# A change to a kernel

A Trainium2 kernel in Tile. Each change is traced through the code before it is run; then its result is given, and at the end why.

## The inputs

From the reference program:

~~~python
D_MODEL = 1024
BATCH = 1
SEQ = 256
DEPTH = 1
CHUNK = 64
D_MIX = 2 * D_MODEL
SSD_WIDTH = D_MIX // 2
SSD_HEAD_DIM = 64
SSD_HEADS = SSD_WIDTH // SSD_HEAD_DIM
SSD_GROUPS = 2
SSD_HPG = SSD_HEADS // SSD_GROUPS
SSD_STATE = 128
SSD_CONV = 4
SSD_CONV_CH = SSD_WIDTH + 2 * SSD_GROUPS * SSD_STATE
SC_WIDTH = D_MIX - SSD_WIDTH
SC_GROUP_DIM = 64
SC_GROUPS = SC_WIDTH // SC_GROUP_DIM
SC_CONV = 3
IN_COLS = SSD_WIDTH + SSD_CONV_CH + SSD_HEADS + 3 * SC_WIDTH
N_EXPERT_GROUPS = 4
EXPERTS_PER_GROUP = 8
N_EXPERTS = N_EXPERT_GROUPS * EXPERTS_PER_GROUP
TOP_K_IN_GROUP = 2
D_FF_EXPERT = D_MODEL // 2
EXPERT_BLOCK = 128
EPS = 1e-6
D_MIX_2 = D_MODEL
D_LRU = D_MIX_2 // 2
LRU_BLOCKS = 8
LRU_BLOCK = D_LRU // LRU_BLOCKS
CONV_WIDTH = 4
LRU_C = 8.0
GLA_HEADS = 4
GLA_DV = (D_MIX_2 - D_LRU) // GLA_HEADS
GLA_DK = GLA_DV // 2
GLA_K = GLA_HEADS * GLA_DK
GLA_V = GLA_HEADS * GLA_DV
GATE_RANK = 16
GATE_TAU = 16.0
D_FF = ((8 * D_MODEL // 3 + 255) // 256) * 256
def setup_inputs(seed=0):
    out = dict(first_inputs(seed))
    for name, value in second_inputs(seed + 1).items():
        if name != "x":
            out[name + "_2"] = value
    return out
def setup_inputs(seed=0):
    import zlib
    import numpy as np
    out = dict(_drawn_inputs(seed))
    spreads = {}
    factors = {'norm1_2': 2.931,
     'lru_ba_2': 42.729,
     'lru_bi_2': 33.63,
     'gla_b_alpha_2': 8.0,
     'gla_norm_2': 6.733,
     'norm2_2': 4.272,
     'final_norm_2': 7.755,
     'conv_b_2': 4.27}
    for name, (base, spread) in spreads.items():
        noise = np.random.default_rng([zlib.crc32(name.encode()), seed]).standard_normal(out[name].shape)
        drawn = base * np.exp(spread * noise) if base else spread * noise
        out[name] = __import__('jax').numpy.asarray(drawn.astype(out[name].dtype))
    for name, factor in factors.items():
        out[name] = (out[name] * factor).astype(out[name].dtype)
    return out
~~~

## The kernel

This version passes the check below. Parts that the changes do not touch are left out, as marked.

~~~python
from collections import deque
from contextlib import ExitStack
import concourse.bass as bass
import concourse.tile as tile
from concourse import mybir
from concourse._compat import with_exitstack
F32 = mybir.dt.float32
F32R = mybir.dt.float32r
I32 = mybir.dt.int32
BF16 = mybir.dt.bfloat16
AF = mybir.ActivationFunctionType
ALU = mybir.AluOpType
AX = mybir.AxisListType
PSUM = bass.MemoryType.PSUM
D = 1024
T = 256
# ... lines 17 to 28 left out
GAINS = 15
P2 = (4, 5, 6, 7, 8, 9, 10, 11, 12)
KT = 13
LATE = 1
PART = 6
# ... lines 34 to 39 stand in the diff
HTT = (250, 250, 251, 256)
NF = 22
MAGIC = float(0x5F3759DF)
LOG1P = (1.0, -0.4999990165233612, 0.3332996368408203, -0.24954134225845337, 0.1967593878507614,
         -0.15305590629577637, 0.10603651404380798, -0.056959498673677444, 0.01985144428908825,
# ... lines 45 to 54 left out
def kernel_body(ctx: ExitStack, tc: tile.TileContext, *aps, dbg=None, stage=9):
# ... lines 56 to 58 left out
    V, S, P, G = nc.vector, nc.scalar, nc.tensor, nc.gpsimd
# ... lines 60 to 62 left out
    const = ctx.enter_context(tc.tile_pool(name="const", bufs=1, reuse_waits="tile"))
# ... lines 64 to 68 left out
    pa = ctx.enter_context(ExitStack())
    work = pa.enter_context(tc.tile_pool(name="pa", bufs=1, reuse_waits="tile"))
    x_in = A["x"].rearrange("o (a p) d -> p (o a) d", p=128)
    h = big.tile([128, 2, D], F32, name="h")
# ... lines 73 to 78 left out
    iot = work.tile([128, 128], I32, name="iot")
    G.iota(iot, pattern=[[1, 128]], base=0, channel_multiplier=-1)
    ident = const.tile([128, 128], F32, name="ident")
    V.tensor_scalar(ident, iot, 0.0, None, op0=ALU.is_equal)
    identb = const.tile([128, 128], BF16, name="identb")
    V.tensor_scalar(identb, iot, 0.0, None, op0=ALU.is_equal)
    after = const.tile([128, 128], BF16, name="after")
# ... lines 86 to 89 left out
    V.tensor_scalar(strict, iot, 0.0, None, op0=ALU.is_gt)
    r1, r2 = Rows(), Rows()
    def gain_rows(nm, eng=None):
        t = big.tile([128, D], F32, name="gain", tag="gain", bufs=2)
        ap = A[nm]
        (eng or nc.sync).dma_start(t, bass.AP(tensor=ap.tensor, offset=ap.offset, ap=[[0, 128], [1, D]]))
# ... lines 96 to 139 left out
    def raw_rows(ap, k0, n=4):
        t = raw_tile([128, 4, D])
        nc.sync.dma_start(t[:, :n, :], wrows(ap, k0, n))
        return t
    rows1 = work.tile([128, 128], F32, name="rows1")
    rows2 = work.tile([128, 128], F32, name="rows2")
    S.activation(small.tile([128, 1], F32, name="one"), ones[:, 0:1], AF.Sqrt)
    gmr = work.tile([16, T], F32, name="gmr", tag="rr")[:8, :128]
    nc.scalar.dma_start(gmr, vec("norm_mix"))
    wdt = work.tile([128, 8, 16], F32, name="wdt")
# ... lines 150 to 154 left out
    alog = const.tile([128, 16], F32, name="alog")
    nc.gpsimd.dma_start(alog, bass.AP(tensor=A["a_log"].tensor, offset=A["a_log"].offset, ap=[[0, 128], [1, 16]]))
# ... lines 157 to 164 left out
    G.iota(wfirst, pattern=[[-1, NE]], base=NE, channel_multiplier=0, allow_small_or_imprecise_dtypes=True)
    slots = const.tile([128, 128], F32, name="slots")
    G.iota(slots, pattern=[[1, 128]], base=-FAR, channel_multiplier=0, allow_small_or_imprecise_dtypes=True)
# ... lines 168 to 179 left out
    def late_sel():
# ... lines 181 to 197 left out
    def rsqrt_of(v, y, tmp, steps=3):
        V.tensor_scalar(tmp.bitcast(I32), v.bitcast(I32), 1, None, op0=ALU.logical_shift_right)
        V.tensor_scalar(y.bitcast(I32), tmp.bitcast(I32), -1.0, MAGIC, op0=ALU.mult, op1=ALU.add)
        for _ in range(steps):
# ... lines 202 to 207 stand in the diff
        V.tensor_scalar(y.bitcast(I32), t.bitcast(I32), -1.0, MAGIC, op0=ALU.mult, op1=ALU.add)
        V.tensor_scalar(v, v, -0.5, None, op0=ALU.mult)
        for _ in range(3):
            for a in range(2):
# ... lines 212 to 214 left out
    def to_channels(src, tiles, hi, lo, quarters=((0, 0), (0, 1), (1, 0), (1, 1))):
        for a, n in quarters:
            pt = tiles(a, n)
            for kk in range(4):
                k = 4 * n + kk
                P.transpose(pt[:, kk, :], src[a][:, k * 128:(k + 1) * 128], ident)
            ks, ts = slice(4 * n, 4 * n + 4), slice(a * 128, (a + 1) * 128)
            S.activation(hi[:, ks, ts], pt, AF.Copy)
            V.tensor_tensor(lo[:, ks, ts], pt, hi[:, ks, ts].bitcast(F32), op=ALU.subtract)
# ... lines 224 to 229 left out
    def keep_warm(pool, n, tag="warm", bufs=1):
        p = pool.tile([128, 128], F32, name="warm", tag=tag, bufs=bufs)
        for _ in range(n):
            P.matmul(p, ones, ident, start=True, stop=True)
    def row_products(po, i, n, act, w, held, hold, order, done=None):
# ... lines 235 to 250 left out
        def tensor_tensor(self, *args, **kw):
            self.op = args, kw
# ... lines 253 to 255 left out
    def hilo(src, shape, bufs=4, parts=1):
# ... lines 257 to 261 left out
        for i in range(parts):
            r = slice(i * shape[0] // parts, (i + 1) * shape[0] // parts)
            S.activation(hv[:, r], src[:, r], AF.Copy)
        lo_on[0].tensor_tensor(lv, src, hv.bitcast(F32), op=ALU.subtract)
        return hv, lv
    def stacked(dst, src, n):
        S.activation(dst[:n], src, AF.Copy)
        V.tensor_tensor(dst[32:32 + n], src, dst[:n].bitcast(F32), op=ALU.subtract)
    def mm3(o, wh, wl, xh, xl, first, last):
        P.matmul(o, wh, xh, start=first, stop=False)
# ... lines 272 to 275 left out
    def at(i, f, *args):
        due.setdefault(i, []).append((f, args))
# ... lines 278 to 286 left out
    def run_units(units, ahead=2, ready=(), pool=lambda i: False):
        n = len(units)
        ready = list(ready)
        while len(ready) < min(ahead, n):
            ready.append(units[len(ready)][0]())
        prev = None
        for i in range(n):
            cur[0] = i
            lo_on[0] = G if pool(i + ahead) else V
            for f, args in pre.pop(i, []):
                f(*args)
            if len(ready) <= i + ahead < n:
                ready.append(units[i + ahead][0]())
            res = units[i][1](ready[i])
            ready[i] = None
            if prev:
                prev()
            for f, args in due.pop(i, []):
                f(*args)
            prev = (lambda f=units[i][2], r=res: f(r)) if units[i][2] else None
        lo_on[0] = V
        cur[0] = n
        if prev:
            prev()
        while due or pre:
            cur[0] = min([*due, *pre])
            for f, args in pre.pop(cur[0], []) + due.pop(cur[0], []):
                f(*args)
# ... lines 315 to 317 left out
    def softplus_parts(x, dst, u):
        S.activation(u, x, AF.Abs)
        S.activation(u, u, AF.Exp, scale=-1.0)
# ... lines 321 to 323 left out
        S.activation(dst, o, AF.Copy, scale=w(n - 1))
# ... lines 325 to 328 left out
    EW, EP = {}, {}
# ... lines 330 to 333 left out
    odd = [(0, "g"), (2, "u")]
    part = (PART, "g")
    for t in odd:
        eloads.remove(t)
    def load_parts(e, m, parts):
        src = (wg if m == "g" else wu)[e].rearrange("(k p) c -> p k c", p=128)
        for t, k0, n in parts:
            nc.sync.dma_start(t, src[:, k0:k0 + n, :])
            for i in range(0, n, 2):
                EP[e, (0 if m == "g" else 4) + (k0 + i) // 2] = t[:, i:i + 2, :]
    def load_expert():
        if eloads:
            e, m = eloads.popleft()
            t = EW[e, m] = raw_tile([128, 4, D] if m == "d" else [128, 8, 512])
            src = {"g": wg, "u": wu, "d": wd}[m][e].rearrange("(k p) c -> p k c", p=128)
            n = (4 if m == "d" else 8) // (4 if e == NE - 1 else 1)
            if (e, m) == part:
                nc.sync.dma_start(t[:, 2:, :], src[:, 2:, :])
                return
            for k in range(0, t.shape[1], n):
                nc.sync.dma_start(t[:, k:k + n, :], src[:, k:k + n, :])
# ... lines 355 to 385 left out
    def piece_split(e, j):
        src = EP[e, j] if (e, j) in EP else EW[e, "g" if j < 4 else "u"][:, 2 * (j % 4):2 * (j % 4) + 2, :]
        return hilo(src, (2, 512))
    wo = A["w_out"][0]
    psum_a = ExitStack()
    xs = work.tile([128, 8, T], F32, name="xs")
    sc = work.tile([128, 8, T], F32, name="sc", tag="sc")
    bc = work.tile([128, 4, T], F32, name="bc", tag="bc")
    rsb = work.tile([128, T], F32, name="rsb")
    R = {}
    pend = deque([("bc", 2048), ("xs0", 1024), ("xs1", 1536),
                  ("c0", 3600), ("v0", 4624), ("b0", 2576), ("c1", 4112), ("v1", 5136), ("b1", 3088),
                  ("z0", 0), ("z1", 512), (2, None), (3, None), (0, None), (1, None)])
    def load_next():
        if pend:
            nm, c0 = pend.popleft()
            R[nm] = raw_cols("w_in", c0, 4 if nm == "bc" else 1) if c0 is not None else raw_rows(wo, 4 * nm)
        else:
            load_expert()
    for i in range(RING):
        if i == 3:
            late_loads()
        load_next()
    with ExitStack() as pp:
        psp = pp.enter_context(tc.tile_pool(name="psA0", bufs=1, space=PSUM, reuse_waits="tile"))
        hnh = work.tile([128, 8, T], F32R, name="hnh", tag="hnh")
        hnl = work.tile([128, 8, T], F32R, name="hnl", tag="hnl")
        keep_warm(psp, W0)
        gm = cols1[:, c_nm:c_nm + 8]
        pt = psp.tile([128, 8], F32, name="gp", tag="gp")
        P.transpose(pt, gmr, ident[:8, :8])
        V.tensor_copy(gm, pt)
        early = []
        for i, (a, n) in enumerate(N_MAJOR):
            pt = psp.tile([128, 4, 128], F32, name="tp", tag="tp", bufs=4)
# ... lines 421 to 427 left out
            for kk in range(4):
                k = 4 * n + kk
                V.scalar_tensor_tensor(hnl[:, k, ts], pt[:, kk, :], gm[:, k:k + 1], hnh[:, k, ts].bitcast(F32),
                                       op0=ALU.mult, op1=ALU.subtract)
        for i in range(2):
            lo_on[0] = G if i else V
            early.append(hilo(R["bc"][:, :, i * 128:i * 128 + 128], (8, 128), parts=2))
        lo_on[0] = V
        keep_warm(psp, W1)
        junk = work.tile([128, 2, D], F32, name="xsq", tag="xdt")
        sq4, v, y = [small.tile([128, 2, 2], F32, name="sq4")] + [small.tile([128, 2], F32, name=n) for n in "vy"]
        for a, n, ns in HALF:
            if n:
                V.scalar_tensor_tensor(junk[:, a, ns], h[:, a, ns], 1.0, h[:, a, ns], op0=ALU.mult, op1=ALU.mult,
                                       accum_out=sq4[:, a, n:n + 1])
            else:
                S.activation(junk[:, a, ns], h[:, a, ns], AF.Square, accum_out=sq4[:, a, n:n + 1])
        V.tensor_tensor(v, sq4[:, :, 0], sq4[:, :, 1], op=ALU.add)
        V.tensor_scalar(v, v, 1.0 / D, EPS, op0=ALU.mult, op1=ALU.add)
# ... lines 447 to 450 left out
        V.tensor_tensor(t, y, y, op=ALU.mult)
        V.tensor_tensor(t, t, v, op=ALU.mult)
        V.scalar_tensor_tensor(y, t, 1.5, y, op0=ALU.add, op1=ALU.mult)
        dg = work.tile([128, 2, 128], F32, name="dg", tag="sq", bufs=2)
        across(y, dg)
    ps = psum_a.enter_context(tc.tile_pool(name="psA", bufs=1, space=PSUM, reuse_waits="tile"))
    sums = ps.tile([64, T], F32, name="sums")
    def scale_rows():
        p = ps.tile([128, T], F32, name="tp", tag="tp")
        P.matmul(p, ones, dg.rearrange("p a b -> p (a b)"), start=True, stop=True)
        S.activation(rsb, p, AF.Copy)
    def col_unit(src, c0, after, m=128, tag="mm", lo_last=False):
        def sp():
            return hilo(src()[:, :, c0:c0 + m], (8, m))
        def mm(w):
            o = ps.tile([128, T], F32, name="mm", tag=tag, bufs={"mm": 3, "op": 2, "pp": 2}.get(tag, 1))
            if lo_last:
                for k in range(8):
                    P.matmul(o[:m], w[0][:, k, :], hnh[:, k, :], start=(k == 0), stop=False)
                    P.matmul(o[:m], w[0][:, k, :], hnl[:, k, :], start=False, stop=False)
                for k in range(8):
                    P.matmul(o[:m], w[1][:, k, :], hnh[:, k, :], start=False, stop=(k == 7))
                return o
            for k in range(8):
                mm3(o[:m], w[0][:, k, :], w[1][:, k, :], hnh[:, k, :], hnl[:, k, :], k == 0, k == 7)
            return o
        return sp, mm, after
    def narrow(src):
        w = split.tile([128, 1024], F32R, name="hi", tag="hi", bufs=4)[:, :384].rearrange("p (k c) -> p k c", k=8)
        V.memset(w[:, :, 16:32].bitcast(F32), 0.0)
        S.activation(w[:, :, 0:16], src, AF.Copy)
        V.tensor_tensor(w[:, :, 32:48], src, w[:, :, 0:16].bitcast(F32), op=ALU.subtract)
        return w
    def narrow_unit(src, after, tag="mm"):
# ... lines 485 to 493 left out
        return (lambda: narrow(src())), mm, after
    dtx = work.tile([16, T], F32, name="dtx")
    ac = work.tile([16, T], F32, name="ac")
    ach = work.tile([64, T], F32R, name="ach")
    nega = work.tile([128, 16], F32, name="nega")
    tmaj = work.tile([128, 5, 16], F32, name="tmaj")
    ts32 = [work.tile([128, 2, 16], F32, name=f"ts{i}") for i in range(3)]
    V.memset(ach.bitcast(F32), 0.0)
    def turned(dst_shape, rows):
        n = rows.shape[0]
        pt = ps.tile(dst_shape, F32, name="tp", tag="tp")
# ... lines 505 to 507 left out
    def turned_back(tok, n):
        pt = ps.tile([16, T], F32, name="tp", tag="tp")
        for b in range(2):
            P.transpose(pt[:n, b * 128:(b + 1) * 128], tok[:, b, :n], ident)
        return pt
    def after_dt(o):
        S.activation(dtx, o[32:48], AF.Copy)
        V.tensor_tensor(dtx, dtx, o[:16], op=ALU.add)
        V.tensor_tensor(dtx, dtx, rsb[:16], op=ALU.mult)
        V.tensor_scalar(dtx, dtx, dtv[:, 0:1], None, op0=ALU.add)
    def dt_a():
        S.activation(nega, alog, AF.Exp)
        V.tensor_copy(ts32[0], turned([128, 2, 16], dtx))
        later(1, dt_b)
    def dt_b():
        softplus_parts(ts32[0], ts32[1], ts32[2])
        later(1, dt_c)
    def dt_c():
        V.scalar_tensor_tensor(tmaj[:, 0:2, :], ts32[0], 0.0, ts32[1], op0=ALU.max, op1=ALU.add)
        V.scalar_tensor_tensor(ts32[2], tmaj[:, 0:2, :], -1.0, nega[:, None, :].to_broadcast([128, 2, 16]),
                               op0=ALU.mult, op1=ALU.mult)
        later(1, dt_d)
    def dt_d():
        pt = turned_back(ts32[2], 16)
# ... lines 532 to 535 left out
    def dt_e():
        S.activation(ach[0:16, :], ac, AF.Copy)
        V.tensor_tensor(ach[32:48, :], ac, ach[0:16, :].bitcast(F32), op=ALU.subtract)
# ... lines 539 to 542 left out
    def turn_rows(rows, cols, r0, n):
        tr = ps.tile([128, 128], F32, name="tp", tag="tp")
        P.transpose(tr[:, :n], rows[r0:r0 + n, :], ident[r0:r0 + n, r0:r0 + n])
        V.tensor_copy(cols[:, r0:r0 + n], tr[:, :n])
    def after_xbc(dst, t):
        def f(o):
            x = work.tile([128, T], F32, name="cx", tag="sq", bufs=2)
            S.activation(x, o, AF.Copy)
            def scale():
                G.tensor_tensor(x, x, rsb, op=ALU.mult)
            def taps():
                acc = work.tile([128, T], F32, name="cacc", bufs=2)
                conv_taps(acc, x, lambda j: cols1[:, c_cw + 12 * j + t:c_cw + 12 * j + t + 1], 4)
                later(1, lambda: S.activation(dst, acc, AF.Silu, bias=cols1[:, c_cb + t:c_cb + t + 1]))
            at(2, scale) if cur[0] < 2 else scale()
            later(1, taps)
            if t == 11 or t in (3, 7):
                load_next()
        return f
    cb = work.tile([128, 2, 384], F32, name="cb")
    def do_cb(g):
        p = ps.tile([128, 384], F32, name="tp", tag="tp")
        P.matmul(p[:, 0:256], bc[:, g, 0:128], bc[:, 2 + g, :], start=True, stop=True)
        P.matmul(p[:, 256:384], bc[:, g, 128:256], bc[:, 2 + g, 128:256], start=True, stop=True)
        S.activation(cb[:, g, :], p, AF.Copy)
    xdt = {}
    def do_xdt(j):
        if j == 0:
            xdt["t"] = work.tile([128, 2, D], F32, name="xdt", tag="xdt")
        p = ps.tile([128, 2, 128], F32, name="tp", tag="tp")
        for b in range(2):
            P.transpose(p[:, b, :], xs[:, j, b * 128:(b + 1) * 128], ident)
        for b in range(2):
            V.tensor_tensor(xdt["t"][:, b, j * 128:(j + 1) * 128].rearrange("p (h c) -> p h c", h=2),
# ... lines 577 to 579 left out
    def do_decay(j):
        e = work.tile([128, 2, 384], F32, name="ed", bufs=2)
        for i in range(2):
            hd = 2 * j + i
            p = ps.tile([128, 384], F32, name="acb", tag="acb", bufs=2)
# ... lines 585 to 589 left out
            for b, r in enumerate((2, 4, 3)):
                s = slice(b * 128, (b + 1) * 128)
                S.activation(e[:, i, s], p[:, s], AF.Exp, bias=tmaj[:, r, hd:hd + 1])
# ... lines 593 to 595 left out
    def do_y(j):
        e = E.pop(j)
        p = ps.tile([128, T], F32, name="yp", tag="yp")
        for i in range(2):
            c = slice(j * 128 + i * 64, j * 128 + (i + 1) * 64)
            P.matmul(p[i * 64:(i + 1) * 64, :], xdt["t"][:, 0, c], e[:, i, 0:256], start=True, stop=False)
            P.matmul(p[i * 64:(i + 1) * 64, 128:256], xdt["t"][:, 1, c], e[:, i, 256:384], start=False, stop=True)
        V.scalar_tensor_tensor(xs[:, j, :], xs[:, j, :], dskip[:, j:j + 1], p, op0=ALU.mult, op1=ALU.add)
    def do_ysq(j):
        sq = work.tile([128, T], F32, name="sq", bufs=2)
        S.activation(sq, xs[:, j, :], AF.Square)
# ... lines 607 to 610 left out
                rows_rstd(sums[32:34, :], 2, 512, "ssd")
        later(1, sm)
    def after_z(j):
        def f(o):
            z = work.tile([128, T], F32, name="cacc", bufs=2)
# ... lines 616 to 622 stand in the diff
                load_next()
        return f
    sst = {}
    def rows_rstd(src, n, c, key):
        v = work.tile([16, T], F32, name="rr", tag="rr")
        sst[key] = hl = work.tile([64, T], F32R, name="hl", tag="hl")
        V.memset(hl.bitcast(F32), 0.0)
# ... lines 630 to 636 stand in the diff
        later(2, end)
    def do_ssd_scale(g):
        p = ps.tile([128, T], F32, name="tp", tag="tp")
        P.matmul(p, sel[:, g:g + 1].to_broadcast([64, 128]), sst["ssd"], start=True, stop=True)
        for j in range(4 * g, 4 * g + 4):
            V.scalar_tensor_tensor(xs[:, j, :], xs[:, j, :], cols1[:, c_ssdn + j:c_ssdn + j + 1], p,
                                   op0=ALU.mult, op1=ALU.mult)
    def make_selb():
        sst["selb"] = selb = work.tile([64, D], F32R, name="selb", tag="bc")
        G.tensor_copy(selb.rearrange("p (h c) -> p h c", h=16),
                      sel.bitcast(F32).unsqueeze(2).to_broadcast([64, 16, 64]))
    def do_sc_scale(j):
        p = ps.tile([128, 2, T], F32, name="acb", tag="acb", bufs=2)
        for i in range(2):
            P.matmul(p[:, i, :], sst["selb"][:, (j + i) * 128:(j + i + 1) * 128], sst["sc"], start=True, stop=True)
        for i in range(j, j + 2):
            V.scalar_tensor_tensor(sc[:, i, :], sc[:, i, :], cols1[:, c_scn + i:c_scn + i + 1], p[:, i - j, :],
                                   op0=ALU.mult, op1=ALU.mult)
    scc = {}
    def after_c(j):
        def f(o):
            if j % 4 == 0:
                scc["t"] = work.tile([128, 4, T], F32, name="scc", tag="scc")
            V.tensor_tensor(scc["t"][:, j % 4, :], o, rsb, op=ALU.mult)
# ... lines 661 to 663 left out
    def after_v(j):
        def f(o):
            u = scc["t"][:, j % 4, :]
            V.tensor_tensor(u, u, o, op=ALU.mult)
            G.tensor_tensor(u, u, rsb, op=ALU.mult)
            later(2, lambda: G.tensor_tensor(sc[:, j, :], sc[:, j, :], rsb, op=ALU.mult))
            later(1, conv_taps, sc[:, j, :], u,
# ... lines 671 to 674 left out
    def after_b(j):
        def f(o):
            V.tensor_tensor(sc[:, j, :], sc[:, j, :], o, op=ALU.mult)
# ... lines 678 to 681 left out
    def do_scsq(j):
        sq = work.tile([128, T], F32, name="sq", bufs=2)
        S.activation(sq, sc[:, j, :], AF.Square)
        def sm():
            P.matmul(sums[0:16, :], half[:, 14 - 2 * j:30 - 2 * j], sq, start=(j == 0), stop=(j == 7))
            if j == 7:
                rows_rstd(sums[0:16, :], 16, 64, "sc")
        later(1, sm)
    def src(nm):
        return lambda: R[nm]
    gains = []
    units = [col_unit(src("bc"), t * 128, after_xbc(bc[:, t, :], 8 + t), lo_last=(t < 2)) for t in range(4)]
    units.append(narrow_unit(lambda: wdt, after_dt))
    units += [col_unit(src(f"xs{t // 4}"), (t % 4) * 128, after_xbc(xs[:, t, :], t)) for t in range(8)]
    for hf in range(2):
        for nm, mk in (("c", after_c), ("v", after_v), ("b", after_b)):
            units += [col_unit(src(f"{nm}{hf}"), i * 128, mk(hf * 4 + i)) for i in range(4)]
    units += [col_unit(src(f"z{j // 4}"), (j % 4) * 128, after_z(j)) for j in range(8)]
    at_pre(2, scale_rows)
    at(2, turn_rows, rows1, cols1, 0, 60)
    at(4, late_sel)
    at(12, turn_rows, rows1, cols1, 64, r1.n - 64)
    at(13, turn_rows, rows2, cols2, 0, r2.n)
    at(15, lambda: G.tensor_tensor(wr, wr, cols2[:, c_nffn:c_nffn + 8].unsqueeze(2).to_broadcast([128, 8, 36]),
                                   op=ALU.mult))
    at(16, lambda: gains.append(gain_rows("norm_ffn")))
    at(7, do_cb, 0)
    at(8, do_cb, 1)
    at(14, dt_a)
    at(18, make_selb)
    for j in range(8):
        at(20 + j, do_xdt, j)
# ... lines 714 to 724 stand in the diff
        if g == 0:
            yhi[m] = work.tile([128, 8, T], F32R, name="yhi", tag=("hnh", "xdt")[m])
            if m == 0:
                lo = work.tile([128, 8, T], F32R, name="ylo", tag="hnl")
                ylo[0, 0], ylo[0, 1] = lo[:, 0:4, :], lo[:, 4:8, :]
        if m == 1:
            ylo[1, g] = work.tile([128, 4, T], F32R, name="ylo", tag=("scc", "bc")[g])
# ... lines 732 to 738 stand in the diff
        V.tensor_tensor(h[:, a, ns], h[:, a, ns], po[a, n], op=ALU.add)
        if a:
            for b in ROUTE[n]:
                early.append(piece_split(*b[1:])) if b[0] == "s" else route(*b)
    ROUTE = [[(0, 0), (0, 1)], [("s", 0, 2), (1, 0), (0,), (1, 1), (1,)]]
    ROUTED = {}
    def route(a, n=None):
        if not ROUTED:
            ROUTED["h"] = work.tile([128, 8, T], F32, name="hT", tag="xdt")
        hT = ROUTED["h"]
        if n is None:
            L = ROUTED[a] = ps.tile([128, 36], F32, name="L", tag="acb", bufs=2)
# ... lines 751 to 753 left out
        pt = ps.tile([128, 4, 128], F32, name="tp", tag=("mm", "tp", "mm", "yp")[2 * a + n], bufs=(3, 1, 3, 1)[2 * a + n])
# ... lines 755 to 761 left out
    def row_unit(k, i):
        def sp():
            return hilo(R[k // 4][:, k % 4:k % 4 + 1, :], (1, D))
        def mm(w):
            if i == 0:
                for a, n, tag, bufs in ((0, 0, "acb", 2), (0, 1, "acb", 2), (1, 0, "yp", 1), (1, 1, "mm", 3)):
                    po[a, n] = ps.tile([128, 512], F32, name="po", tag=tag, bufs=bufs)
            row_products(po, i, 16, (yhi[k // 8][:, k % 8, :], ylo[k // 8, k % 8 // 4][:, k % 4, :]), w, held, 2, A_MAJOR,
                         add_rows)
            if i % 4 == 3:
                load_next()
        return sp, mm, None
    korder = list(range(8, 16)) + list(range(8))
    units += [row_unit(k, i) for i, k in enumerate(korder)]
    at(46, lambda: load_parts(*odd[0], [(work.tile([128, 4, 512], F32, name="rawx", tag="sc"), 0, 4)]))
    at(53, lambda: load_parts(*odd[0], [(work.tile([128, 2, 512], F32, name="rawx", tag="scc"), 4, 2),
                                        (big.tile([128, 2, 512], F32, name="rawx", tag="gain", bufs=2), 6, 2)]))
    first, early = early, []
    for j in range(2):
        at(len(units) - 3 + j, lambda j=j: early.append(piece_split(0, j)))
    at(48, lambda: S.activation(small.tile([128, 1], F32, name="one"), ones[:, 0:1], AF.Sqrt))
    run_units(units, ready=first)
    ss = small.tile([128, 2], F32, name="ss")
    L = [ROUTED[a] for a in range(2)]
    keep_warm(ps, WARM, "tp")
    pa.close()
    dump("h1", h)
    if stage == 1:
        psum_a.close()
        return
# ... lines 792 to 802 left out
    xn = mo.tile([128, 2, D], F32, name="xnf")
    rkm = mo.tile([128, 2, NE], F32, name="rkm")
    gt = mo.tile([128, 2, NE], F32, name="gtd")
    cnti = mo.tile([1, NE], I32, name="cnti")
    cmax = mo.tile([1, 1], I32, name="cmax")
    mx_stack = ExitStack()
    mx = mx_stack.enter_context(tc.tile_pool(name="mx", bufs=1, reuse_waits="tile"))
    mr_stack = ExitStack()
    more_raw(mr_stack.enter_context(tc.tile_pool(name="mr", bufs=1, reuse_waits="tile")), 2)
    for _ in range(2):
        load_expert()
    XS = {}
    for a in range(2):
        G.tensor_tensor(xn[:, a, :], h[:, a, :], gains[0], op=ALU.mult)
    sq = mx.tile([128, D], F32, name="sq", tag="xse0")
    for a in range(2):
        S.activation(sq, h[:, a, :], AF.Square, accum_out=ss[:, a:a + 1])
    load_parts(*odd[1], [(mx.tile([128, 4, 512], F32, name="rawx", tag="xse1"), 0, 4)] +
               [(big.tile([128, 2, 512], F32, name="rawx", tag="gain", bufs=2), k, 2) for k in (4, 6)])
    load_parts(*part, [(mx.tile([128, 2, 512], F32, name="rawq"), 0, 2)])
    v, rs, t = [small.tile([128, 2], F32, name=n) for n in "vyt"]
    G.tensor_scalar(v, ss, 1.0 / D, EPS, op0=ALU.mult, op1=ALU.add)
    S.activation(t, v, AF.Sqrt)
    S.activation(small.tile([128, 1], F32, name="one"), ones[:, 0:1], AF.Exp)
# ... lines 827 to 830 left out
    def rstd():
        V.reciprocal(rs, t)
        G.tensor_tensor(t, rs, rs, op=ALU.mult)
        G.tensor_tensor(t, t, v, op=ALU.mult)
        G.tensor_scalar(t, t, -0.5, 1.5, op0=ALU.mult, op1=ALU.add)
        G.tensor_tensor(rs, rs, t, op=ALU.mult)
# ... lines 837 to 853 left out
    def rank():
# ... lines 855 to 857 left out
        keep_warm(ps, WARM2, "tp")
# ... lines 859 to 882 left out
    for a in range(2):
        V.tensor_tensor(ex[:, a, :], gl[a], mg[:, a, :].to_broadcast([128, 4]), op=ALU.subtract)
    V.tensor_tensor(d, m2, m1, op=ALU.subtract)
    for a in range(2):
        S.activation(ex[:, a, :], ex[:, a, :], AF.Exp, scale=rs[:, a:a + 1], accum_out=gw[:, a, :])
        S.activation(d[:, a, :], d[:, a, :], AF.Exp, scale=rs[:, a:a + 1])
    S.activation(small.tile([128, 1], F32, name="one"), ones[:, 0:1], AF.Silu)
# ... lines 890 to 895 left out
        V.tensor_scalar(g1, d, 1.0, None, op0=ALU.add)
        V.tensor_tensor(g1, g1, gw, op=ALU.mult)
        V.reciprocal(g1, g1)
        V.tensor_tensor(g2, g1, d, op=ALU.mult)
# ... lines 900 to 904 left out
    with ExitStack() as pp:
# ... lines 906 to 933 left out
        def gather(g, hf):
# ... lines 935 to 947 left out
            src = p.rearrange("p k (e c) -> p k e c", e=4)
# ... lines 949 to 1143 left out
        ps = pp.enter_context(tc.tile_pool(name="psE", bufs=1, space=PSUM, reuse_waits="tile"))
# ... lines 1145 to 1182 left out
        run_units([piece(e, j) for e in range(NE) for j in range(8)], ready=early, pool=lambda i: i in EPOOL)
# ... lines 1184 to 1189 left out
    with ExitStack() as pc:
        hnh, hnl = X2["hi"], X2["lo"]
        mix = ExitStack()
        mw = mix.enter_context(tc.tile_pool(name="mw", bufs=1, reuse_waits="tile"))
        rsb = mw.tile([128, T], F32, name="rsb")
# ... lines 1195 to 1215 left out
        ps = psm.enter_context(tc.tile_pool(name="psC", bufs=1, space=PSUM, reuse_waits="tile"))
# ... lines 1217 to 1243 left out
        def after_lx(t):
            def f(o):
# ... lines 1246 to 1250 left out
                def first():
# ... lines 1252 to 1263 left out
            p = ps.tile([128, 2, T], F32, name="tp", tag="tq")
# ... lines 1265 to 1307 left out
        def after_z(o):
            z1 = za[:16, 0, :]
            V.tensor_tensor(z1, o[32:48], rsb[32:48], op=ALU.mult)
            V.tensor_tensor(zs, o[:16], rsb[:16], op=ALU.mult)
            V.tensor_tensor(zs, zs, z1, op=ALU.add)
            later_pre(1, zf)
        def zf():
            Z["p"] = p = ps.tile([128, 2, T], F32, name="tp", tag="tp")
# ... lines 1316 to 1318 left out
        def zexp():
# ... lines 1320 to 1322 left out
            S.activation(zu, zu, AF.Exp, scale=-1.0)
            S.activation(small.tile([128, 1], F32, name="one"), ones[:, 0:1], AF.Sigmoid)
            poly = log1p_steps(zu, za)
            def steps(n):
                for _ in range(n):
# ... lines 1328 to 1333 left out
        def la():
            V.scalar_tensor_tensor(zb, zb, 0.0, za, op0=ALU.min, op1=ALU.subtract)
# ... lines 1336 to 1339 left out
            V.tensor_tensor(za.rearrange(c4, c=4), be.to_broadcast([128, 2, 4, 64]), bv, op=ALU.subtract)
            later(2, lambda: [S.activation(za, za, AF.Exp, scale=1.0 / 16),
                              S.activation(eb.unsqueeze(3), be, AF.Exp, scale=1.0 / 16)])
# ... lines 1343 to 1347 left out
        def after_k(j):
            return lambda o: V.tensor_tensor(kd[:, j, :], o, rsb, op=ALU.mult)
        def after_q(j):
            def f(o):
                V.scalar_tensor_tensor(qs[:, j, :], o, 0.125, rsb, op0=ALU.mult, op1=ALU.mult)
# ... lines 1353 to 1355 left out
        def k_turn():
            p = ps.tile([128, 2, 256], F32, name="tp", tag="tp")
# ... lines 1358 to 1362 left out
        def v_unit(i):
            def sp():
                return hilo(R2["v"][:, 2 * i:2 * i + 2, :], (2, 512))
            def mm(w):
                if i == 0:
                    Z["v"] = [ps.tile([128, 512], F32, name="op", tag="op", bufs=2) for _ in range(2)]
# ... lines 1369 to 1375 left out
            def af(_):
# ... lines 1377 to 1382 left out
        def update(c):
            r = slice((c % 2) * 64, (c % 2) * 64 + 64)
            p = ps.tile([128, 2, 128], F32, name="tp", tag="tp")
# ... lines 1386 to 1397 left out
        def scores(a):
            sT[a] = mw.tile([128, 4, 128], F32, name="sT", tag=("zu", "za")[a])
            ts = slice(a * 128, (a + 1) * 128)
            for s in range(2):
                p = ps.tile([128, 2, 128], F32, name="sc", tag=("tq", "ss")[s])
# ... lines 1403 to 1407 left out
        def after_g(hd):
            def f(o):
                if hd % 2 == 0:
                    Z["sg", hd // 2] = mw.tile([128, 2, T], F32, name="sg", tag=("wab0", "wab1")[hd // 2])
                V.tensor_tensor(Z["sg", hd // 2][:, hd % 2, :], o, rsb, op=ALU.mult)
# ... lines 1413 to 1418 left out
        def og_gate():
            for i in range(2):
                o = Z["og", i]
                G.tensor_tensor(o, o, Z["sg", i], op=ALU.mult)
# ... lines 1423 to 1445 left out
        def gla_norm0():
            Z["nv"] = mw.tile([4, T], F32, name="nv", tag="zs")
            S.activation(Z["nv"], Z["ss"], AF.Copy, scale=1.0 / 128)
            Z["nr"] = mw.tile([64, T], F32R, name="nr", tag="cmask")
            G.memset(Z["nr"].bitcast(F32), 0.0)
        def gla_norm1():
            p = ps.tile([128, 2, 4], F32, name="tp", tag="tp")
            for b in range(2):
# ... lines 1454 to 1467 stand in the diff
                P.transpose(p[:, b * 128:(b + 1) * 128], n3[1][:, b, :], ident)
            stacked(Z["nr"], p, 4)
        def gla_scale(i):
            Z["bn", i] = p = ps.tile([128, 2, T], F32, name="bn", tag=("tp", "tq")[i])
# ... lines 1472 to 1474 left out
        def gla_split(i):
# ... lines 1476 to 1482 left out
            V.tensor_tensor(lo, o, hi.bitcast(F32), op=ALU.subtract)
            act[i] = hi, lo
        po = {}
        def rows_mm(k, n_k, act_, w, tags, hold, order, done):
            if k == 0:
                for i, (a, n, _) in enumerate(HALF):
# ... lines 1489 to 1491 left out
        def mixed(a, n):
            ns = slice(n * 512, (n + 1) * 512)
            if not x3:
                x3.extend(X2["mw2"].tile([128, D], F32, name="x3", tag=t) for t in ("gl", "vt"))
            V.tensor_tensor(h[:, a, ns], h[:, a, ns], po[a, n], op=ALU.add)
            (V if a else G).tensor_tensor(x3[a][:, ns], h[:, a, ns], gains[2][:, ns], op=ALU.mult)
            for b in TURN3.get((a, n), ()):
                to_channels(x3, lambda a, n: ps.tile([128, 4, 128], F32, name="tp", tag=("tp", "tq", "ss", "mm")[2 * a + n],
                                                     bufs=(1, 1, 1, 3)[2 * a + n]), hnh, hnl, [b])
        x3 = []
        def row_unit2(k):
# ... lines 1503 to 1510 left out
            return (lambda: hilo(R2["wo", k // 4][:, k % 4:k % 4 + 1, :], (1, D))), mm, None
# ... lines 1512 to 1515 left out
        units = [narrow_unit(lambda: wz2, from_scale(after_z), tag="ss")]
        units += [col_unit(src2("kq"), 256 + j * 128, from_scale(after_k(j))) for j in range(2)]
        units += [col_unit(src2("kq"), j * 128, from_scale(after_q(j)), tag=("mm", "op")[j])
                  for j in range(2)]
        units += [col_unit(src2("lx"), t * 128, after_lx(t), tag="mm" if t else "op") for t in range(4)]
        units += [v_unit(i) for i in range(4)]
        units += [col_unit(src2("lg"), t * 128, after_lg(t)) for t in range(4)]
        units += [col_unit(src2("g"), t * 128, after_g(t)) for t in range(4)]
        units += [row_unit2(i) for i in range(8)]
# ... lines 1525 to 1554 left out
        at_pre(SCALE, lambda: across_mm(dg, rsb, ps.tile([128, T], F32, name="rsp", tag="tq")))
# ... lines 1556 to 1560 left out
        for j in range(2):
            at(len(units) - 2 + j, lambda j=j: early3.append(hilo(R2["fi", 0][:, :, j, 0:128], (8, 128))))
        run_units(units, ready=early2, pool=lambda i: i in P2)
# ... lines 1564 to 1566 left out
        late = pc.enter_context(tc.tile_pool(name="late", bufs=1, reuse_waits="tile"))
        xn = late.tile([128, 2, D], F32, name="xn3")
        rsb = late.tile([128, T], F32, name="rsb3")
        dg = late.tile([128, 2, 128], F32, name="dg3")
        junk = late.tile([128, 512], F32, name="junk")
        def squares():
            for a, n, ns in HALF:
                S.activation(junk, h[:, a, ns], AF.Square, accum_out=X2["sh"][:, a, n:n + 1])
        def mean_rstd():
            V.tensor_tensor(v1, X2["sh"][:, :, 0], X2["sh"][:, :, 1], op=ALU.add)
            V.tensor_scalar(v1, v1, 1.0 / D, EPS, op0=ALU.mult, op1=ALU.add)
            rstd_chain(v1, y1, t2)
        with ExitStack() as pp:
# ... lines 1580 to 1582 left out
            def gate_unit(f):
                def after(o):
                    t = sgf[f] = late.tile([128, T], F32, name="sgf", bufs=3)
                    V.tensor_tensor(t, o, rsb, op=ALU.mult)
                    def silu():
                        S.activation(t, t, AF.Silu)
                        G.tensor_tensor(t, t, rsb, op=ALU.mult)
                    (later(1, silu) if f else silu())
                return col_unit(lambda: R2["fi", f // 2][:, :, 0, :], (f % 2) * 128, after if f > 1 else lambda o: at(SCALE3, after, o),
                                tag="pp" if f == 2 else "mm")
            def up_unit(f):
# ... lines 1594 to 1601 left out
                return col_unit(lambda: R2["fi", f // 2][:, :, 1, :], (f % 2) * 128, after, tag="pp" if f == 1 else "mm")
            def act_split(f, t):
# ... lines 1604 to 1606 left out
                V.tensor_tensor(lo, t, hi.bitcast(F32), op=ALU.subtract)
# ... lines 1608 to 1610 left out
            def final(a, n):
# ... lines 1612 to 1614 left out
                S.activation(junk, h[:, a, ns], AF.Square, accum_out=(s0, s1)[n])
# ... lines 1616 to 1631 left out
            units = []
# ... lines 1633 to 1666 left out
~~~

## The check

Each version is built for the chip and then run in the instruction-level simulator with its race detector on. The run must end, and the outputs must be finite and agree with the reference within bounds. A version can fail by a data race, a semaphore race, a deadlock, NaN or inf, wrong values, a read of memory that it has not written, or a refusal by the build. The simulator fills memory that was never written with NaN and refuses most reads of bytes that still belong to an earlier tile. Tile gives a tile its slot at its first write; tiles of one tag take their slots in the order in which the code first writes them, while other ready work may be reordered; a deadlock over slots is found when the kernel is built. The race detector takes semaphore waits and drains, with what follows from them, as order. Queue order serves between TensorE's matmuls and transposes, except in the row-tile case below; on another engine it does not order a compute instruction's write after an earlier compute instruction's read, whatever the distance. It also counts as data races, when nothing orders them, two engines on one PSUM bank and 32-partition quadrant, reads included; two matmuls from different row tiles of one tiling mode into one bank and quadrant; and two Pool instructions in which different Q7 cores both read or both write the same 16 partitions, the cores being counted from each operand's start partition. A wait on an engine's compute instruction covers its earlier compute instructions. Most reads of SBUF or PSUM bytes last written under another tensor's name are refused, padding included.

## Change 1, to the kernel above

~~~diff
--- before.py
+++ after.py
@@ -34,6 +34,10 @@
 LEAD = 5
 DOWN0 = (3, 4, 5, 6)
 WARM2 = 4
+LOP = ()
+NRP = ()
+SCS = (42, 43, 45, 46)
+SPL = (43, 46)
 W0 = 5
 W1 = 8
 EPOOL = ()
@@ -202,6 +206,15 @@
             V.scalar_tensor_tensor(tmp, y, -0.5, y, op0=ALU.mult, op1=ALU.mult)
             V.tensor_tensor(tmp, tmp, v, op=ALU.mult)
             V.scalar_tensor_tensor(y, tmp, 1.5, y, op0=ALU.add, op1=ALU.mult)
+    def rsqrt_pool(v, y, t):
+        V.tensor_scalar(t.bitcast(I32), v.bitcast(I32), 1, None, op0=ALU.logical_shift_right)
+        V.tensor_scalar(y.bitcast(I32), t.bitcast(I32), -1.0, MAGIC, op0=ALU.mult, op1=ALU.add)
+        G.tensor_scalar(v, v, -0.5, None, op0=ALU.mult)
+        for _ in range(3):
+            G.tensor_tensor(t, y, y, op=ALU.mult)
+            G.tensor_tensor(t, t, v, op=ALU.mult)
+            G.tensor_scalar(t, t, 1.5, None, op0=ALU.add)
+            G.tensor_tensor(y, y, t, op=ALU.mult)
     HALF = [(a, n, slice(n * 512, (n + 1) * 512)) for a in range(2) for n in range(2)]
     def rstd_chain(v, y, t):
         V.tensor_scalar(t.bitcast(I32), v.bitcast(I32), 1, None, op0=ALU.logical_shift_right)
@@ -616,7 +629,7 @@
             V.tensor_tensor(z, o, rsb, op=ALU.mult)
             S.activation(z, z, AF.Silu)
             def gate():
-                V.tensor_tensor(xs[:, j, :], xs[:, j, :], z, op=ALU.mult)
+                (G if j < 6 else V).tensor_tensor(xs[:, j, :], xs[:, j, :], z, op=ALU.mult)
                 later(1, do_ysq, j)
             later(j < 7, gate)
             if j % 4 == 3:
@@ -630,7 +643,8 @@
         S.activation(v[:n], src, AF.Copy, scale=1.0 / c)
         def mid():
             V.tensor_scalar(ts32[0][:, :, :n], turned([128, 2, 16], v[:n])[:, :, :n], EPS, None, op0=ALU.add)
-            rsqrt_of(ts32[0][:, :, :n], ts32[1][:, :, :n], ts32[2][:, :, :n])
+            x, y, t = [i[:, :, :n] for i in ts32]
+            (rsqrt_pool if key in NRP else rsqrt_of)(x, y, t)
         def end():
             stacked(hl, turned_back(ts32[1], n)[:n], n)
         later(1, mid)
@@ -714,11 +728,11 @@
         at(20 + 2 * j, do_decay, j)
         at(23 + 2 * j, do_y, j)
         if j % 2 == 0:
-            at(42 + j // 4, do_sc_scale, j)
+            at(SCS[j // 2], do_sc_scale, j)
     for g in range(2):
-        at(43 + g, lambda g=g: split_rows(1, g))
-        at(50 + g, do_ssd_scale, g)
-        at(51 + g, lambda g=g: split_rows(0, g))
+        at(SPL[g], lambda g=g: split_rows(1, g))
+        at(50 + 2 * g, do_ssd_scale, g)
+        at(51 + 2 * g, lambda g=g: split_rows(0, g))
     po, yhi = {}, {}
     ylo = {}
     def split_rows(m, g):
@@ -732,7 +746,7 @@
         js = slice(4 * g, 4 * g + 4)
         src = (xs, sc)[m][:, js, :]
         S.activation(yhi[m][:, js, :], src, AF.Copy)
-        V.tensor_tensor(ylo[m, g], src, yhi[m][:, js, :].bitcast(F32), op=ALU.subtract)
+        (G if m in LOP else V).tensor_tensor(ylo[m, g], src, yhi[m][:, js, :].bitcast(F32), op=ALU.subtract)
     held = []
     def add_rows(a, n):
         ns = slice(n * 512, (n + 1) * 512)
@@ -1454,14 +1468,7 @@
                 P.transpose(p[:, b, :], Z["nv"][:, b * 128:(b + 1) * 128], ident[:4, :4])
             v, y, t = n3
             V.tensor_scalar(v, p, EPS, None, op0=ALU.add)
-            V.tensor_scalar(t.bitcast(I32), v.bitcast(I32), 1, None, op0=ALU.logical_shift_right)
-            V.tensor_scalar(y.bitcast(I32), t.bitcast(I32), -1.0, MAGIC, op0=ALU.mult, op1=ALU.add)
-            G.tensor_scalar(v, v, -0.5, None, op0=ALU.mult)
-            for _ in range(3):
-                G.tensor_tensor(t, y, y, op=ALU.mult)
-                G.tensor_tensor(t, t, v, op=ALU.mult)
-                G.tensor_scalar(t, t, 1.5, None, op0=ALU.add)
-                G.tensor_tensor(y, y, t, op=ALU.mult)
+            rsqrt_pool(v, y, t)
         def gla_norm2():
             p = ps.tile([4, T], F32, name="tp", tag="tp")
             for b in range(2):
~~~

### Trace

**Step 1. The diff, in order.**
- Constants: `LOP = ()`, `NRP = ()`, `SCS = (42, 43, 45, 46)`, `SPL = (43, 46)`.
- `rsqrt_pool(v, y, t)`: a new helper with two integer steps on Vector and the Newton steps on Pool.
- `after_z.gate`: the product into `xs[:, j, :]` moves to Pool for j < 6.
- `rows_rstd.mid`: selects the helper through `NRP` and slices `ts32`.
- Schedule: `do_sc_scale` moves from 42, 42, 43, 43 to 42, 43, 45, 46 (PSUM tag `acb`, 2 slots). `split_rows(1, g)` moves from 43, 44 to 43, 46. `do_ssd_scale(1)` moves from 51 to 52, and `split_rows(0, 1)` from 52 to 53.
- `split_rows`: the low part is chosen through `LOP`.
- `gla_norm1`: its inline body is replaced by `rsqrt_pool(v, y, t)`.

**Step 2. Helper and selectors.** `LOP` and `NRP` are empty, so `split_rows` stays on Vector and `rows_rstd` still calls `rsqrt_of` on the same three slices. In `gla_norm1` the helper issues the removed lines with the same operands: shift, MAGIC, times -0.5, three Newton rounds. `v`, `y`, `t` are the SBUF tiles of `n3`; PSUM `p` is read by Vector beforehand. No wait disappears, and these hunks change nothing.

**Step 3. Pool gate.** `G.tensor_tensor(xs[:, j, :], xs[:, j, :], z, op=ALU.mult)` reads SBUF `xs` and the SBUF tile `z` (tag `cacc`). The Trainium skill's page on PSUM bars GpSimd from PSUM only, and neither operand lies there. `z` was written by `V.tensor_tensor` and `S.activation(z, z, AF.Silu)`. Those are tile accesses, so Tile places the semaphores to Pool and from Pool to `do_ysq`. All operands start at partition 0, so each Q7 core keeps to its own 16 partitions. Legal and ordered.

**Step 4. Unit numbers.** `bc` takes 0 to 3, the narrow unit 4, `xs` 5 to 12. The c, v, b columns take 2 × 12 units, 13 to 36. The z units are 37 to 44. The sixteen row units are 45 to 60, with `korder` 8..15 then 0..7. So unit 45 is k=8, unit 49 is k=12, unit 53 is k=0, unit 57 is k=4 and unit 60 is k=7. In `run_units` the call `units[i][1](ready[i])` comes before `due.pop(i, [])`.

**Step 5. Are the splits in time for their readers?**
- k=8 at 45 needs `ylo[1, 0]`: scales at 42 and 43, split at 43. At 43 the scale was registered first, since its `at` loop stands earlier.
- k=12 at 49 needs `ylo[1, 1]`: scales at 45 and 46, split at 46, in that order.
- k=0 at 53 needs the split at 51, after the scale at 50.
- k=4 at 57 needs the split at 53, after the scale at 52.

Every value is traced before its read.

**Step 6. SBUF tags touched by the move.** `selb` has tag `bc`; its last reader is now `do_sc_scale(6)` at 46, and `ylo[1, 1]` takes `bc` immediately afterwards in the same list. The `rawx` load with tag `sc` at 46 is registered after both loops, so it follows the last reads of `sc`. Is `hl` overwritten too early? `after_z(7)` runs as `prev` in unit 45; `gate` reaches `later(1, do_ysq, j)`, which has a further `later(1, sm)` before `rows_rstd`. The body of `later` is left out, but by its use the new `hl` comes around 47, after the last scale at 46. A release exists for each of these slots without needing the successor.

**Step 7. PSUM tag `acb`.** `do_sc_scale` takes `ps.tile([128, 2, T], F32, name="acb", tag="acb", bufs=2)`: 2 × 256 × 4 = 2048 bytes, one bank per slot. Who else takes `acb` near 45? `row_unit.mm` at i == 0 has `((0, 0, "acb", 2), (0, 1, "acb", 2), (1, 0, "yp", 1), (1, 1, "mm", 3))`. Hence unit 45 makes `po[0, 0]` and `po[0, 1]` the owners of both `acb` slots from their first matmul. Formerly the last scale stood at 43, ahead of them. Now:
- 42: scale(0), evacuated by Vector, slot released.
- 43: scale(2), likewise.
- 45: mm first; `po[0, 0]` and `po[0, 1]` take both slots; then scale(4) asks for one.
- 46: k=9 accumulates; then scale(6) asks for one.

**Step 8. When does `po` let go?** Its reader is `V.tensor_tensor(h[:, a, ns], h[:, a, ns], po[a, n], op=ALU.add)` in `add_rows`, passed as `done` for a sum over n = 16 rows. It can only run after k=15 and k=0..7, the last in unit 60. The k=12 product in unit 49 reads `yhi[1][:, 4, :]` and `ylo[1, 1]`, written by `split_rows(1, 1)`, which reads `sc[:, 4:8, :]`. Those are rewritten by scale(4) and scale(6), each of which needs an `acb` slot. The cycle is: scale(4) → release of `po[0, *]` → sum complete → k=12 → split (1, 1) → scale(4).

**Step 9. Could `held` with `hold` 2 postpone the first writes of `po` past 46?** The body of `row_products` is left out. The printed structure speaks against it. `split` gives `hi` 4 buffers, and `run_units` stays 2 ahead. Holding k=8 and k=9 at the start would mean that in unit 47 the split for unit 49 is written before the products are issued, with weights 45, 46, 47, 48 live and a fifth slot needed. That would already block the passing version. Holding the last two fits: at 60, weights 59 and 60 plus the two early pieces from 58 and 59 make four. The `done` callback per (a, n) also belongs to the end. So the writes in unit 45 are taken as immediate.

**Step 10. Could reordering rescue it?** Tiles of one tag are first written in code order, and `po[0, 0]`, `po[0, 1]` precede scale(4) and scale(6) in the code. Other ready work does not free a slot.

**Step 11. Remaining place.** `do_ssd_scale(1)` at 52 takes `tp`, with one slot and short-lived readers. `po` does not use `tp`, so it gets its bank.

**Step 12. Weighing.** The Pool gate, the helper and the SBUF tags close. The `acb` cycle holds on every schedule once unit 45 writes `po`, and it is met when slots are assigned at build. The one reservation is the unseen body of `row_products`. The forecast is a deadlock over the two `acb` slots.

Verdict before the run: it deadlocks (chance of passing: 7 in 100).

### Result

The version deadlocked.

~~~text
DeadlockException: Deadlock detected!
Tile rawx_2245 (needed by I-2246, InstDMACopy from kernel.py::354) is waiting for a slot of tag 'sc' of pool 'pa' (bufs=1); all of that tag's slots are held by sc_135.
Tile acb_2211 (needed by I-2212, InstMatmult from kernel.py::665) is waiting for a slot of tag 'acb' (without tag= or offset=, a tile's tag is its name) of pool 'psA' (bufs=2); all of that tag's slots are held by po_2190, po_2191.
If the tiles on a line above must be live at the same time, raise bufs= for their tag or give some of them another tag.
  line 1670, in kernel: with _tile.TileContext(nc) as tc:
~~~

## Trying a fix

Step 8 found this cycle. `acb_2211`, at line 665, is the scale tile at 45; `po_2190` and `po_2191` hold both slots. `rawx_2245` merely waits behind `sc_135`. `SCS` must finish the scales before unit 45; `SPL` can stay at 43 and 46.

~~~diff
--- before.py
+++ after.py
@@ -37,5 +37,5 @@
 LOP = ()
 NRP = ()
-SCS = (42, 43, 45, 46)
+SCS = (42, 43, 44, 44)
 SPL = (43, 46)
 W0 = 5
~~~

Both late scales are now issued after unit 44's matmuls and before unit 45 first writes `po`. Their `acb` readers are Vector products that need no row product, so both slots come free. The split at 46 still follows them, precedes k=12 at 49 and precedes the `sc` load registered after it. The remaining risk is a second fault hidden in the Pool gate or the later ssd schedule; both traced clean, so it weighs little. Chance of passing: 92 in 100.

The patched version passed the check.

The run confirms that the build finds slots for all scales and that the outputs pass; the patched version was not run on a chip. The patch cures the fault. It gives up the placement of scales 4 and 6 beside the first row products and keeps the Pool gate and the other moves. No run tested those hunks alone. The try's "must finish the scales before unit 45" holds while the scales take `acb` and `po` takes both of its slots there. By the printed code, a tag that `po` never takes, such as `tp`, would also avoid this cycle.

## Why change 1 failed

The deciding rule comes from Tile's slot order: tiles of one tag are first written in code order, so a later request cannot pass a tile that owns its slot, even when that tile's release depends on it. Before the change all four scales were registered at 42 and 43. They had taken and returned their `acb` slots before unit 45 gave both to `po`.

On a chip. The build stops while the instructions are being ordered, so no program exists and nothing reaches a chip.

The trace in hindsight. Steps 7 and 8 decided it, and they hold. Step 9 rested on the left-out body of `row_products`; the message settles its doubt, since the `po` tiles did hold the slots. Its argument that a fifth live weight would already block the passing version does not follow: the split for unit 49 would only wait for the products of k=8, which do not need that split. Step 6 placed the `rawx` load after the last reads of `sc` in code order. That holds, and its wait in the message is a consequence of the same cycle. The last sentence of step 6 is false, and so is step 12 where it says that the SBUF tags close. The old `bc` and `hl` tiles are released only after scale(6), which waits for `po`. The sum in `po` needs their successors: `ylo[1, 1]` in `bc`, and the new `hl` through the ssd scale and the splits that follow it. These waits lie on the same cycle over `acb` and go with it. No second fault was named, and the patched version showed none.

To carry over. When a scheduled call that takes a tag is moved later, find the tiles that are now written before it and own all slots of that tag. Check whether their release needs the moved call's result or a slot that the call must free first. Within one unit index, the unit's matmuls come before the calls due there.
